# A change to a kernel

A Trainium2 kernel in Tile. Each change is traced through the code before it is run; then its result is given, and at the end why.

## The inputs

From the reference program:

~~~python
D_MODEL = 1024
BATCH = 1
SEQ = 1024
DEPTH = 1
PLE_DIM = 256
MIX_WIDTH = D_MODEL
POOL_WIDTH = MIX_WIDTH // 2
POOL_WINDOWS = (2, 4, 8, 16)
N_POOL_GROUPS = len(POOL_WINDOWS)
POOL_GROUP = POOL_WIDTH // N_POOL_GROUPS
HEAD_DIM = 64
ATTN_WIDTH = MIX_WIDTH - POOL_WIDTH
N_Q_HEADS = ATTN_WIDTH // HEAD_DIM
N_KV_HEADS = 2
GQA_GROUP = N_Q_HEADS // N_KV_HEADS
KV_WIDTH = N_KV_HEADS * HEAD_DIM
IN_WIDTH = POOL_WIDTH + ATTN_WIDTH + 2 * KV_WIDTH
WINDOW = 128
BLOCK = 128
D_FF = 4 * D_MODEL
LN_EPS = 1e-5
DEEPNORM_ALPHA = (2 * DEPTH) ** 0.25
DEEPNORM_BETA = (8 * DEPTH) ** -0.25
NEG_INF = -1e30
kernel_name = "hymba_pool_swa_deepnorm_layer"
_drawn_inputs = setup_inputs
def setup_inputs(seed: int = 0) -> dict:
    key = jax.random.key(seed)
    ks = jax.random.split(key, 16)
    f32 = jnp.float32
    def nrm(k, shape, std):
        return jax.random.normal(k, shape, f32) * std
    return {
        "x": nrm(ks[0], (BATCH, SEQ, D_MODEL), 1.0),
        "p": nrm(ks[1], (DEPTH, BATCH, SEQ, PLE_DIM), 1.0),
        "w_in": nrm(ks[2], (DEPTH, D_MODEL, IN_WIDTH), D_MODEL ** -0.5),
        "w_pool": nrm(ks[3], (DEPTH, N_POOL_GROUPS, POOL_GROUP, POOL_GROUP), POOL_GROUP ** -0.5),
        "pool_scale": 1.0 + nrm(ks[4], (DEPTH, POOL_WIDTH), 0.1),
        "attn_sinks": nrm(ks[5], (DEPTH, N_Q_HEADS), 0.5),
        "w_out": nrm(ks[6], (DEPTH, MIX_WIDTH, D_MODEL), MIX_WIDTH ** -0.5 * DEEPNORM_BETA),
        "ln1_g": 1.0 + nrm(ks[7], (DEPTH, D_MODEL), 0.05),
        "ln1_b": nrm(ks[8], (DEPTH, D_MODEL), 0.02),
        "w_ff1": nrm(ks[9], (DEPTH, D_MODEL, D_FF), D_MODEL ** -0.5),
        "w_ff2": nrm(ks[10], (DEPTH, D_FF, D_MODEL), D_FF ** -0.5 * DEEPNORM_BETA),
        "ln2_g": 1.0 + nrm(ks[11], (DEPTH, D_MODEL), 0.05),
        "ln2_b": nrm(ks[12], (DEPTH, D_MODEL), 0.02),
        "w_ple": nrm(ks[13], (DEPTH, PLE_DIM, D_MODEL), PLE_DIM ** -0.5),
        "w_ple_gate": nrm(ks[14], (DEPTH, D_MODEL, D_MODEL), D_MODEL ** -0.5),
        "b_ple_gate": nrm(ks[15], (DEPTH, D_MODEL), 0.02),
    }
def setup_inputs(seed=0):
    import zlib
    import numpy as np
    out = dict(_drawn_inputs(seed))
    spreads = {}
    factors = {'attn_sinks': 8.0, 'ln1_b': 3.163, 'ln2_b': 3.22, 'b_ple_gate': 8.0}
    for name, (base, spread) in spreads.items():
        noise = np.random.default_rng([zlib.crc32(name.encode()), seed]).standard_normal(out[name].shape)
        drawn = base * np.exp(spread * noise) if base else spread * noise
        out[name] = __import__('jax').numpy.asarray(drawn.astype(out[name].dtype))
    for name, factor in factors.items():
        out[name] = (out[name] * factor).astype(out[name].dtype)
    return out
~~~

## The kernel

This version passes the check below.

~~~python
import concourse.bass as bass
import concourse.tile as tile
from concourse import mybir
from concourse.masks import make_identity
from concourse._compat import with_exitstack
from contextlib import ExitStack
F32 = mybir.dt.float32
F32R = mybir.dt.float32r
AF = mybir.ActivationFunctionType
ALU = mybir.AluOpType
P = 128
D = 1024
S = 1024
HALF = 512
NT = S // P
NK = D // P
DFF = 4096
NPAIR = DFF // P // 2
NQUAD = NPAIR // 2
NH = 8
HD = 64
LN_EPS = 1e-5
ALPHA = 2.0 ** 0.25
WINDOWS = (2, 4, 8, 16)
PAD = 16
SLOPES = [2.0 ** -(h + 1) for h in range(NH)]
FIRST = ((2, 0, 1), (0, 0, 2), (1, 0, 2), (2, 1, 2), (0, 2, 4), (2, 2, 4), (1, 2, 4), (0, 4, 8), (2, 4, 6), (1, 4, 8), (2, 6, 8))
PRODUCTS = {
    1: (((0, 0, 1), (1, 1, 1)), ((0, 0, 1), (1, 1, 1)), ((0, 0, 1), (1, 1, 1))),
    2: (((1, 0, 1), (1, 1, 1)), ((0, 0, 1),), ((1, 0, 1), (1, 1, -1))),
    3: (((0, 0, 1),), ((0, 1, 1), (1, 1, -1)), ((0, 1, 1),)),
    4: (((1, 1, 1),), ((1, 0, 1), (0, 0, -1)), ((1, 0, 1),)),
    5: (((0, 0, 1), (0, 1, 1)), ((1, 1, 1),), ((0, 0, -1), (0, 1, 1))),
    6: (((1, 0, 1), (0, 0, -1)), ((0, 0, 1), (0, 1, 1)), ((1, 1, 1),)),
    7: (((0, 1, 1), (1, 1, -1)), ((1, 0, 1), (1, 1, 1)), ((0, 0, 1),)),
}
SEQUENCE = (1, 5, 4, 3, 7, 6, 2)
MERGE = {7: 4, 6: 3}
QORDER = (6, 7, 0, 1, 2, 3, 4, 5)
NKEEP = 2
STEPS = {
    "a11": ("11", "A", False),
    "s2": ("T2", "B", False),
    "s3": ("T3", "Y", False),
    "s1": ("T1", "Z", False),
    "a12": ("21", "A", True),
    "s4": ("22", "Z", True),
    "a22": ("T4", "Y", True),
}
BLOCK = {"a11": 0, "a12": 1, "a21": 2, "a22": 3}
NPRE = 8
AHEAD = 4
@with_exitstack
def layer(ctx, tc, xT, x, pT, w_in, w_pool, pscale, sinks, w_out, ln1, w1, w2, ln2, w_ple, w_gate, bgate, bias, rcount, out):
    nc = tc.nc
    PSUM = bass.MemoryType.PSUM
    cp = ctx.enter_context(tc.tile_pool(name="cp", bufs=1))
    sb = ctx.enter_context(tc.tile_pool(name="sb", bufs=1))
    uid = [0]
    def nm(s):
        uid[0] += 1
        return f"{s}_{uid[0]}"
    def big(shape, dt=F32R):
        return sb.tile(shape, dt, tag="c", bufs=6, name=nm("c"))
    def wt(shape, dt=F32R):
        return sb.tile(shape, dt, tag="w", bufs=2, name=nm("w"))
    def nat(shape, dt=F32):
        return sb.tile(shape, dt, tag="n", bufs=8, name=nm("n"))
    def stage(shape):
        return sb.tile(shape, F32, tag="st", bufs=2, name=nm("st"))
    def small(shape):
        return sb.tile(shape, F32, tag="sm", bufs=10, name=nm("sm"))
    def high(dst, src, scale=None):
        if scale is None:
            nc.scalar.copy(out=dst, in_=src)
        else:
            nc.scalar.mul(out=dst, in_=src, mul=scale)
    def low(eng, dst, src, hi):
        eng.tensor_tensor(out=dst, in0=src, in1=hi.bitcast(F32), op=ALU.subtract)
    def load_split(dst_h, dst_l, src, shape, eng, st=None):
        st = stage(shape) if st is None else st
        nc.sync.dma_start(out=st, in_=src)
        high(dst_h, st)
        low(eng, dst_l, st, dst_h)
    def mm3(o, ah, al, bh, bl, first, last, more=False):
        nc.tensor.matmul(o, ah, bh, start=first, stop=False, skip_group_check=more)
        nc.tensor.matmul(o, ah, bl, start=False, stop=False, skip_group_check=more)
        nc.tensor.matmul(o, al, bh, start=False, stop=last, skip_group_check=more)
    def add(o, a, b, op=ALU.add):
        nc.vector.tensor_tensor(out=o, in0=a, in1=b, op=op)
    ident = cp.tile([P, P], F32, name="ident")
    make_identity(nc, ident)
    mhalf = cp.tile([P, 1], F32, name="mhalf")
    nc.vector.memset(mhalf, -0.5)
    h_dram = [tc.dram_tile([P, D], F32, name=f"hd{n}") for n in range(NT)]
    f_dram = [tc.dram_tile([P, 2, 2, 2, HALF], F32, name=f"fd{q}") for q in range(NQUAD - NKEEP)]
    pa_ctx = ExitStack()
    pa = pa_ctx.enter_context(tc.tile_pool(name="pa", bufs=1))
    ps_ctx = ExitStack()
    ps = ps_ctx.enter_context(tc.tile_pool(name="ps", bufs=1, space=PSUM))
    def keep(shape, dt=F32R):
        return pa.tile(shape, dt, tag="k", bufs=3, name=nm("k"))
    def tmp(shape, dt=F32):
        return pa.tile(shape, dt, tag="tmp", bufs=1, name=nm("tmp"))
    def row(shape, dt=F32):
        return pa.tile(shape, dt, tag="h", bufs=6, name=nm("h"))
    def acc_ps():
        return ps.tile([P, HALF], F32, tag="mm", bufs=4, name=nm("mm"))
    def tr_ps():
        return ps.tile([P, 4, P], F32, tag="pt", bufs=2, name=nm("pt"))
    xs = [[big([P, 2, 4, HALF]) for _ in range(2)] for _ in range(2)]
    def load_x(t):
        for kp in range(4):
            d = xs[t][kp // 2][:, :, (kp % 2) * 2 : (kp % 2) * 2 + 2, :]
            load_split(d[:, 0], d[:, 1], xT[t, kp], None, nc.vector, nat([P, 2, HALF]))
    def z_mm(o, w, t, k):
        xk = xs[t][k // 4]
        mm3(o, w[:, 0, k, :], w[:, 1, k, :], xk[:, 0, k % 4, :], xk[:, 1, k % 4, :], k == 0, k == NK - 1)
    def z_tile(c, t):
        w = wt([P, 2, NK, P])
        load_split(w[:, 0], w[:, 1], w_in[c], [P, NK, P], nc.vector)
        o = acc_ps()
        for k in range(NK):
            z_mm(o, w, t, k)
        return o
    def z_first():
        w = [wt([P, 2, NK, P]) for _ in range(2)]
        raw = [stage([P, NK, P]) for _ in range(2)]
        xr = [nat([P, 2, HALF]) for _ in range(4)]
        def w_part(c, a, b):
            load_split(w[c][:, 0, a:b], w[c][:, 1, a:b], w_in[c, :, a:b], None, nc.vector, raw[c][:, a:b])
        def x_part(a, b):
            d = xs[0][a // 4][:, :, a % 4 : a % 4 + b - a, :]
            load_split(d[:, 0], d[:, 1], xT[0, a // 2, :, a % 2 : a % 2 + b - a, :], None, nc.vector, xr[a // 2][:, a % 2 : a % 2 + b - a])
        for c, a, b in FIRST:
            if c < 2:
                w_part(c, a, b)
            else:
                x_part(a, b)
        os = [acc_ps() for _ in range(2)]
        for k in range(NK):
            for c in range(2):
                z_mm(os[c], w[c], 0, k)
        return os
    KH = [None] * 2
    def keys(t, o):
        KH[t] = keep([P, 2, 2, HALF])
        for g in range(2):
            r = slice(g * HD, (g + 1) * HD)
            high(KH[t][0:HD, 0, g, :], o[r, :])
            high(KH[t][HD:P, 0, g, :], o[r, :])
            low(nc.vector, KH[t][0:HD, 1, g, :], o[r, :], KH[t][0:HD, 0, g, :])
            low(nc.vector, KH[t][HD:P, 1, g, :], o[r, :], KH[t][HD:P, 0, g, :])
    VV = [None]
    def values(t, o):
        if t == 0:
            VV[0] = keep([P, NT, 2, 2, HD])
        vt = row([P, HALF])
        nc.scalar.copy(out=vt, in_=o)
        pv = tr_ps()
        for b in range(4):
            nc.tensor.transpose(pv[:, b, :], vt[:, b * P : (b + 1) * P], ident)
        v4 = pv.rearrange("p b (g d) -> p b g d", g=2)
        dst = VV[0][:, 4 * t : 4 * t + 4]
        for g in range(2):
            high(dst[:, :, g, 0, :], v4[:, :, g, :])
            low(nc.vector, dst[:, :, g, 1, :], v4[:, :, g, :], dst[:, :, g, 0, :])
    QQ = [[None] * 4 for _ in range(2)]
    def queries(t, half):
        for j in (2 * half, 2 * half + 1):
            o = z_tile(2 + j, t)
            q = nat([P, 2, HALF], F32R)
            QQ[t][j] = q
            for i in range(2):
                r = slice(i * HD, (i + 1) * HD)
                sc = HD ** -0.5 / SLOPES[2 * j + i]
                high(q[0:HD, i, :], o[r, :], sc)
                nc.vector.scalar_tensor_tensor(
                    out=q[HD:P, i, :], in0=o[r, :], scalar=sc, in1=q[0:HD, i, :].bitcast(F32),
                    op0=ALU.mult, op1=ALU.subtract,
                )
    mixA = [None] * 2
    def attention(n):
        t, c = n // 4, (n % 4) * P
        yt = pa.tile([P, 4, P], F32, tag="y", bufs=2, name=nm("y"))
        lo = 0 if n else 1
        k0 = lo * P
        for g in range(2):
            e = pa.tile([P, 4, 2 * P + 1], F32, tag="e", bufs=2, name=nm("e"))
            st = small([P, 16])
            for j in range(2):
                s = ps.tile([P, 2, 2 * P], F32, tag="s", bufs=1, name=nm("s"))
                for i in range(2):
                    ql = QQ[t][2 * g + j][:, i, c : c + P]
                    if n % 4:
                        parts = [(slice(0, 2 * P), KH[t], c - P, 2 * P)]
                    elif n:
                        parts = [(slice(0, P), KH[t - 1], HALF - P, P), (slice(P, 2 * P), KH[t], c, P)]
                    else:
                        parts = [(slice(P, 2 * P), KH[t], c, P)]
                    for dst, kt, kk, kn in parts:
                        nc.tensor.matmul(s[:, i, dst], ql, kt[:, 0, g, kk : kk + kn], start=True, stop=False)
                        nc.tensor.matmul(s[:, i, dst], ql, kt[:, 1, g, kk : kk + kn], start=False, stop=True)
                for i in range(2):
                    h = 4 * g + 2 * j + i
                    nc.vector.tensor_tensor_reduce(
                        out=e[:, 2 * j + i, k0 : 2 * P], in0=s[:, i, k0 : 2 * P], in1=nd[:, k0 : 2 * P],
                        scale=SLOPES[h], scalar=sink_sb[:, h : h + 1], op0=ALU.add, op1=ALU.max,
                        accum_out=st[:, 2 * j + i : 2 * j + i + 1],
                    )
            nc.gpsimd.tensor_copy(out=e[:, :, 2 * P], in_=sink_sb[:, 4 * g : 4 * g + 4])
            nc.vector.tensor_scalar(out=st[:, 4:8], in0=st[:, 0:4], scalar1=-1.0, scalar2=None, op0=ALU.mult)
            for i in range(4):
                nc.scalar.activation(
                    out=e[:, i, k0 : 2 * P + 1], in_=e[:, i, k0 : 2 * P + 1], func=AF.Exp,
                    bias=st[:, 4 + i : 5 + i], scale=1.0, accum_out=st[:, 8 + i : 9 + i],
                )
            nc.vector.reciprocal(out=st[:, 12:16], in_=st[:, 8:12])
            for i in range(4):
                nc.vector.tensor_scalar(
                    out=e[:, i, k0 : 2 * P], in0=e[:, i, k0 : 2 * P], scalar1=st[:, 12 + i : 13 + i], scalar2=None, op0=ALU.mult
                )
            av = ps.tile([P, HALF], F32, tag="av", bufs=1, name=nm("av"))
            for kb in range(lo, 2):
                pt = tr_ps()
                for i in range(4):
                    nc.tensor.transpose(pt[:, i, :], e[:, i, kb * P : (kb + 1) * P], ident)
                pp = pa.tile([P, 2, 4, P], F32R, tag="pp", bufs=2, name=nm("pp"))
                high(pp[:, 0], pt)
                low(nc.vector, pp[:, 1], pt, pp[:, 0])
                blk = n - 1 + kb
                nc.tensor.matmul(av, VV[0][:, blk, g], pp[:, 0], start=(kb == lo), stop=False)
                nc.tensor.matmul(av, VV[0][:, blk, g], pp[:, 1], start=False, stop=(kb == 1))
            yl = pa.tile([P, HALF], F32, tag="yl", bufs=1, name=nm("yl"))
            nc.scalar.copy(out=yl[0:HD], in_=av[HD:P, :])
            nc.vector.tensor_tensor(
                out=yt[g * HD : (g + 1) * HD].rearrange("p a b -> p (a b)"), in0=av[0:HD, :], in1=yl[0:HD], op=ALU.add
            )
        if n % 4 == 0:
            mixA[t] = big([P, 2, 4, HALF])
        m = mixA[t]
        high(m[:, 0, :, c : c + P], yt)
        low(nc.gpsimd, m[:, 1, :, c : c + P], yt, m[:, 0, :, c : c + P])
    mixP = [None] * 2
    wp = pa.tile([P, 2, 4, P], F32R, name="wp")
    halo = pa.tile([P, 4, PAD], F32, name="halo")
    nc.gpsimd.memset(halo, 0.0)
    steps = [(gi, t) for t in range(2) for gi in (3, 2, 1, 0)]
    ahead = []
    def pooling(n):
        for _ in range(n):
            while steps and len(ahead) < 2:
                gi, t = steps.pop(0)
                ahead.append((gi, t, z_tile(6 + gi, t)))
            pool_group(*ahead.pop(0))
    def pool_group(gi, t, o):
        win = WINDOWS[gi]
        u = row([P, PAD + HALF])
        nc.gpsimd.tensor_copy(out=u[:, 0:PAD], in_=halo[:, gi, :])
        nc.scalar.copy(out=u[:, PAD:], in_=o)
        if t == 0:
            nc.gpsimd.tensor_copy(out=halo[:, gi, :], in_=u[:, HALF : HALF + PAD])
        sums = [row([P, PAD + HALF]) for _ in range(2)]
        cur, a, side = 1, u, 0
        while cur < win:
            d0 = 2 * cur - 1
            b = sums[side]
            nc.gpsimd.tensor_tensor(out=b[:, d0:], in0=a[:, d0:], in1=a[:, d0 - cur : PAD + HALF - cur], op=ALU.add)
            a, side, cur = b, 1 - side, 2 * cur
        dd = sums[side][:, PAD:]
        nc.vector.scalar_tensor_tensor(
            out=dd, in0=a[:, PAD:], scalar=1.0 / win, in1=u[:, PAD:], op0=ALU.mult, op1=ALU.subtract
        )
        if t == 0:
            f = win - 1
            nc.gpsimd.tensor_tensor(out=dd[:, 0:f], in0=a[:, PAD : PAD + f], in1=rc[:, 0:f], op=ALU.mult)
            nc.gpsimd.tensor_tensor(out=dd[:, 0:f], in0=dd[:, 0:f], in1=u[:, PAD : PAD + f], op=ALU.subtract)
        dT = tmp([P, 2, HALF], F32R)
        high(dT[:, 0], dd)
        low(nc.gpsimd, dT[:, 1], dd, dT[:, 0])
        y = acc_ps()
        mm3(y, wp[:, 0, gi, :], wp[:, 1, gi, :], dT[:, 0], dT[:, 1], True, True)
        if mixP[t] is None:
            mixP[t] = big([P, 2, 4, HALF])
        m = mixP[t]
        high(m[:, 0, gi, :], y, psc[:, gi : gi + 1])
        nc.vector.scalar_tensor_tensor(
            out=m[:, 1, gi, :], in0=y, scalar=psc[:, gi : gi + 1], in1=m[:, 0, gi, :].bitcast(F32),
            op0=ALU.mult, op1=ALU.subtract,
        )
    first = z_first()
    keys(0, first[0])
    sink_sb = pa.tile([P, NH], F32, name="sink_sb")
    nc.sync.dma_start(out=sink_sb, in_=sinks.partition_broadcast(P))
    psc = pa.tile([P, 4], F32, name="psc")
    nc.sync.dma_start(out=psc, in_=pscale)
    rc = pa.tile([P, PAD], F32, name="rc")
    nc.sync.dma_start(out=rc, in_=rcount.partition_broadcast(P))
    nd = pa.tile([P, 2 * P], F32, name="nd")
    nc.sync.dma_start(out=nd, in_=bias)
    values(0, first[1])
    hn = [None] * NT
    def layer_norm(y, gb, plus):
        st = small([P, 2, 6])
        for i in range(2):
            nc.vector.bn_stats(out=st[:, i, :], in_=y[:, i * HALF : (i + 1) * HALF])
        mv = small([P, 8])
        nc.vector.bn_aggr(out=mv[:, 0:2], in_=st.rearrange("p a b -> p (a b)"))
        v, r0, e, r, m = (mv[:, i : i + 1] for i in range(2, 7))
        nc.vector.tensor_scalar(out=v, in0=mv[:, 1:2], scalar1=LN_EPS, scalar2=None, op0=ALU.add)
        nc.gpsimd.tensor_tensor(out=r0, in0=v, in1=mhalf, op=ALU.pow)
        nc.vector.scalar_tensor_tensor(out=e, in0=r0, scalar=v, in1=r0, op0=ALU.mult, op1=ALU.mult)
        nc.vector.tensor_scalar(out=e, in0=e, scalar1=-0.5, scalar2=1.5, op0=ALU.mult, op1=ALU.add)
        nc.vector.tensor_tensor(out=r, in0=r0, in1=e, op=ALU.mult)
        nc.vector.tensor_scalar(out=m, in0=mv[:, 0:1], scalar1=-1.0, scalar2=None, op0=ALU.mult)
        nc.scalar.activation(out=y, in_=y, func=AF.Identity, bias=m, scale=1.0)
        nc.vector.scalar_tensor_tensor(out=y, in0=y, scalar=r, in1=gb[0], op0=ALU.mult, op1=ALU.mult)
        for i in range(2):
            cs = slice(i * HALF, (i + 1) * HALF)
            plus[i].tensor_tensor(out=y[:, cs], in0=y[:, cs], in1=gb[1][:, cs], op=ALU.add)
    def transposed(y, j, pt):
        for k in range(4):
            kt = 4 * j + k
            nc.tensor.transpose(pt[:, k, :], y[:, kt * P : (kt + 1) * P], ident)
        return pt
    def out_load(dst, dh, kk, st):
        load_split(dst[:, 0], dst[:, 1], w_out[dh, kk], None, nc.gpsimd, st)
    def out_mm(o, n, k, w):
        m = (mixP if k < 4 else mixA)[n // 4]
        c = (n % 4) * P
        mm3(o, m[:, 0, k % 4, c : c + P], m[:, 1, k % 4, c : c + P], w[:, 0, k % 2, :], w[:, 1, k % 2, :], k == 0, k == NK - 1)
    def residual(n, dh, o):
        v = hn[n][:, dh * HALF : (dh + 1) * HALF]
        nc.vector.scalar_tensor_tensor(out=v, in0=v, scalar=ALPHA, in1=o, op0=ALU.mult, op1=ALU.add)
    def out_left(t, staging):
        blocks = range(4 * t, 4 * t + 4)
        for n in blocks:
            hn[n] = nat([P, D])
            nc.sync.dma_start(out=hn[n], in_=x[n * P : (n + 1) * P, :])
        os = [acc_ps() for _ in blocks]
        for k in range(NK):
            if k % 2 == 0:
                w = wt([P, 2, 2, HALF])
                out_load(w, 0, k // 2, staging())
            for n in blocks:
                out_mm(os[n % 4], n, k, w)
        for n in blocks:
            residual(n, 0, os[n % 4])
    wo = []
    def out_right(n):
        o = acc_ps()
        for k in range(NK):
            out_mm(o, n, k, wo[k // 4][:, k // 2 % 2])
        residual(n, 1, o)
    queries(0, 0)
    load_x(1)
    queries(0, 1)
    for n in range(4):
        attention(n)
    queries(1, 0)
    load_split(wp[:, 0], wp[:, 1], w_pool, [P, 4, P], nc.gpsimd)
    pooling(1)
    keys(1, z_tile(0, 1))
    pooling(2)
    queries(1, 1)
    values(1, z_tile(1, 1))
    attention(4)
    pooling(1)
    attention(5)
    pooling(1)
    attention(6)
    pooling(3)
    attention(7)
    pa_ctx.close()
    p1 = ctx.enter_context(tc.tile_pool(name="p1", bufs=1, reuse_waits="tile"))
    def temp(shape=(P, HALF)):
        return p1.tile(list(shape), F32, tag="t", bufs=6, name=nm("t"))
    def part(shape=(P, 2, 4, P), dt=F32R):
        return p1.tile(list(shape), dt, tag="ws", bufs=6, name=nm("ws"))
    def wide(tag, shape, dt):
        return p1.tile(shape, dt, tag=tag, bufs=1, name=nm(tag))
    X = {}
    raw = [None] * 4
    def split_to(name, c, src, eng):
        cs = slice(c * P, (c + 1) * P)
        dh = X[name][:, 0, :, cs]
        high(dh, src)
        low(eng, X[name][:, 1, :, cs], src, dh)
    def tr_av():
        return ps.tile([P, 4, P], F32, tag="av", bufs=1, name=nm("av"))
    def norm1(n):
        t, c = n // 4, n % 4
        layer_norm(hn[n], gb1, (nc.gpsimd, nc.gpsimd))
        a = transposed(hn[n], 0, tr_ps())
        b = transposed(hn[n], 1, tr_av())
        if t == 0:
            raw[c] = nat([P, 2, 4, P])
            nc.scalar.copy(out=raw[c][:, 0], in_=a)
            split_to("11", c, a, nc.vector)
            nc.scalar.copy(out=raw[c][:, 1], in_=b)
            split_to("21", c, b, nc.vector)
        else:
            r12, t1, t2 = (temp((P, 4, P)) for _ in range(3))
            nc.scalar.copy(out=r12, in_=a)
            add(t1, a, raw[c][:, 0], ALU.subtract)
            add(t2, b, t1, ALU.subtract)
            split_to("22", c, b, nc.vector)
            add(r12, b, r12, ALU.subtract)
            split_to("T1", c, t1, nc.gpsimd)
            split_to("T2", c, t2, nc.gpsimd)
            split_to("T3", c, r12, nc.vector)
            nc.gpsimd.tensor_tensor(out=t2, in0=raw[c][:, 1], in1=t2, op=ALU.subtract)
            split_to("T4", c, t2, nc.gpsimd)
        nc.scalar.mul(out=hn[n], in_=hn[n], mul=ALPHA)
        nc.gpsimd.dma_start(out=h_dram[n], in_=hn[n])
    def w_split(src):
        s = part()
        high(s[:, 0], src)
        low(nc.vector, s[:, 1], src, s[:, 0])
        return s
    def prod(o, s, name, more=False):
        xb = X[name]
        for k in range(4):
            mm3(o, s[:, 0, k, :], s[:, 1, k, :], xb[:, 0, k, :], xb[:, 1, k, :], k == 0 and not more, k == 3, more)
    def relu2(dst, src):
        nc.scalar.activation(out=dst, in_=src, func=AF.Relu)
        nc.scalar.activation(out=dst, in_=dst, func=AF.Square)
    def early(p):
        r = wt([P, 2, 4, P], F32)
        nc.sync.dma_start(out=r, in_=w1[p, :, 0:2])
        s = [w_split(r[:, i]) for i in range(2)]
        o = acc_ps()
        prod(o, s[0], "11")
        nc.scalar.copy(out=pre[:, p], in_=o)
        def rest():
            prod(o, s[1], "21", True)
            v = temp()
            relu2(v, o)
            nc.gpsimd.dma_start(out=f_dram[p // 2][:, 0, 0, p % 2], in_=v)
        return rest
    out_left(0, lambda: stage([P, 2, HALF]))
    for j in range(2):
        w = big([P, 2, 2, 2, HALF])
        for i in range(2):
            out_load(w[:, i], 1, 2 * j + i, stage([P, 2, HALF]))
        wo.append(w)
    gb1 = [stage([P, D]) for _ in range(2)]
    for j in range(2):
        nc.sync.dma_start(out=gb1[j], in_=ln1[j].partition_broadcast(P))
    for n in range(4):
        out_right(n)
    X["11"], X["21"] = (big([P, 2, 4, HALF]) for _ in range(2))
    for n in range(4):
        norm1(n)
    out_left(1, lambda: part((P, 2, HALF), F32))
    for n in range(4, NT):
        out_right(n)
    pre = wide("pre", [P, NPRE, HALF], F32)
    X["22"] = wide("x7", [P, 2, 4, HALF], F32R)
    for name in ("T1", "T2", "T3", "T4"):
        X[name] = big([P, 2, 4, HALF])
    rest = early(0)
    for p in range(1, NPRE + 1):
        if p % 2 and p // 2 < 4:
            norm1(4 + p // 2)
        after = early(p) if p < NPRE else None
        rest()
        rest = after
    ps_ctx.close()
    pf = ctx.enter_context(tc.tile_pool(name="pf", bufs=1, space=PSUM, reuse_waits="tile"))
    def bank(shape=(P, HALF)):
        return pf.tile(list(shape), F32, tag="f", bufs=8, name=nm("f"))
    raws, sums = {}, {}
    def source(p, name):
        if p not in raws:
            raws[p] = wt([P, 4, 4, P], F32)
            nc.sync.dma_start(out=raws[p], in_=w1[p])
        r = raws[p]
        if name in BLOCK:
            return r[:, BLOCK[name]]
        if name == "s2":
            sums[p] = stage([P, 2, 4, P])
            add(sums[p][:, 0], r[:, 2], r[:, 3])
            add(sums[p][:, 1], sums[p][:, 0], r[:, 0], ALU.subtract)
        elif name == "s3":
            add(r[:, 2], r[:, 0], r[:, 2], ALU.subtract)
            return r[:, 2]
        elif name == "s4":
            add(sums[p][:, 1], r[:, 1], sums[p][:, 1], ALU.subtract)
        return sums[p][:, 0 if name == "s1" else 1]
    FF = {}
    def hidden_block(p, m, n, make):
        key = (p // 2, m, n)
        if key not in FF:
            FF[key] = nat([P, 2, HALF])
        dst = FF[key][:, p % 2, :]
        make(dst)
        if p % 2 and p // 2 < NQUAD - NKEEP:
            nc.gpsimd.dma_start(out=f_dram[p // 2][:, m, n], in_=FF[key])
    B, U = {}, {}
    def square_sum(u, o):
        def make(dst):
            add(dst, u, o)
            relu2(dst, dst)
        return make
    def square_sum_v(u, o):
        def make(dst):
            add(dst, u, o)
            nc.vector.scalar_tensor_tensor(out=dst, in0=dst, scalar=0.0, in1=dst, op0=ALU.max, op1=ALU.mult)
        return make
    def finish(p, name):
        if name == "a11":
            U[p, 1] = temp()
            nc.scalar.copy(out=U[p, 1], in_=B[p, "A"])
        elif name == "s2":
            U[p, 2] = temp()
            add(U[p, 2], pre[:, p] if p < NPRE else U[p, 1], B[p, "B"])
        elif name == "s3":
            U[p, 3] = temp()
            add(U[p, 3], U[p, 2], B[p, "Y"])
        elif name == "s1":
            hidden_block(p, 1, 1, square_sum(U[p, 3], B[p, "Z"]))
        elif name == "a12":
            hidden_block(p, 0, 0, lambda dst: relu2(dst, B[p, "A"]))
        elif name == "a22":
            hidden_block(p, 1, 0, square_sum(U[p, 2], B[p, "Y"]))
        else:
            hidden_block(p, 0, 1, square_sum_v(U[p, 2], B[p, "Z"]))
    order = []
    for p in range(NPAIR - 2):
        order += [(p, name) for name in STEPS if p >= NPRE or name not in ("a11", "a12")]
    for name in STEPS:
        order += [(p, name) for p in (NPAIR - 2, NPAIR - 1)]
    ready = {}
    for i in range(len(order) + AHEAD):
        if i < len(order):
            ready[i] = w_split(source(*order[i]))
        if i < AHEAD:
            continue
        p, name = order[i - AHEAD]
        xb, where, more = STEPS[name]
        if not more:
            B[p, where] = bank()
        prod(B[p, where], ready.pop(i - AHEAD), xb, more)
        finish(p, name)
    def incoming(shape=(P, 2, HALF)):
        return part(shape, F32)
    hidden = {}
    def hid(q, t, k):
        return hidden[q][:, k, t] if q in hidden else FF[q, k, t]
    SIGN = {1: ALU.add, -1: ALU.subtract}
    units = [(i, q) for i in SEQUENCE for q in QORDER]
    blocks, operands = {}, {}
    right = wide("x7", [P, 2, 2, 2, HALF], F32R)
    def fetch(u):
        i, q = units[u]
        tb = PRODUCTS[i][1]
        first = incoming()
        nc.sync.dma_start(out=first, in_=w2[q, tb[0][0], tb[0][1]])
        blocks[u] = [first]
        if len(tb) == 2:
            src = w2[q, tb[1][0], tb[1][1]]
            if tb[1][2] == 1:
                nc.gpsimd.dma_start(out=first, in_=src, accum_op=ALU.add)
            else:
                second = incoming()
                nc.sync.dma_start(out=second, in_=src)
                blocks[u].append(second)
    def split2(s, src):
        high(s[:, 0], src)
        low(nc.vector, s[:, 1], src, s[:, 0])
        return s
    def prepare(u):
        i, q = units[u]
        ta = PRODUCTS[i][0]
        a = hid(q, *ta[0][:2])
        if len(ta) == 2:
            sa = stage([P, 2, HALF])
            eng = nc.gpsimd if i in (6, 2) else nc.vector
            eng.tensor_tensor(out=sa, in0=a, in1=hid(q, *ta[1][:2]), op=SIGN[ta[1][2]])
            a = sa
        b = blocks[u]
        if len(b) == 2:
            add(b[0], b[0], b[1], ALU.subtract)
        operands[u] = split2(wt([P, 2, 2, HALF]), a), split2(right[:, u % 2], b[0])
    def multiply(u, banks):
        i, q = units[u]
        a, b = operands.pop(u)
        first, last, more = q == QORDER[0], q == QORDER[-1], i in MERGE
        for r in range(2):
            for c in range(4):
                cs = slice(c * P, (c + 1) * P)
                mm3(banks[c], a[:, 0, r, cs], a[:, 1, r, cs], b[:, 0, r, :], b[:, 1, r, :], first and r == 0 and not more, last and r == 1, more)
    acc = []
    def gather(i, c, bk):
        copies = {}
        for t, dh, sign in PRODUCTS[i][2]:
            n, cs = 4 * t + c, slice(dh * HALF, (dh + 1) * HALF)
            if i in (7, 6, 2):
                add(acc[n][:, cs], acc[n][:, cs], bk, SIGN[sign])
                continue
            if sign not in copies:
                copies[sign] = temp()
                high(copies[sign], bk, None if sign == 1 else -1.0)
            nc.gpsimd.dma_start(out=h_dram[n][:, cs], in_=copies[sign], accum_op=ALU.add)
    gates = {}
    def gate_load(j):
        if j == 0:
            gates["b"] = nat([P, D])
            nc.sync.dma_start(out=gates["b"], in_=bgate.partition_broadcast(P))
        w = gates[j] = big([P, 2, 2, D])
        src = w_gate[2 * j * P :] if j < 4 else (w_ple, pT)[j - 4]
        for k in range(2):
            load_split(w[:, 0, k], w[:, 1, k], src[k * P : (k + 1) * P, :], None, nc.vector, incoming((P, D)))
    def gate_in(n):
        h2 = wt([P, 2, NK, P])
        for j in range(2):
            pt = transposed(acc[n], j, bank((P, 4, P)))
            dh = h2[:, 0, 4 * j : 4 * j + 4, :]
            high(dh, pt)
            low(nc.vector, h2[:, 1, 4 * j : 4 * j + 4, :], pt, dh)
        return h2
    def norm2(n):
        layer_norm(acc[n], gb2, (nc.gpsimd, nc.vector))
    for u in range(3):
        fetch(u)
    prepare(0)
    banks_of, pending = {}, []
    for u, (i, q) in enumerate(units):
        k = QORDER.index(q)
        if u < NQUAD - NKEEP:
            hidden[u] = big([P, 2, 2, 2, HALF], F32)
            nc.sync.dma_start(out=hidden[u], in_=f_dram[u])
        if u + 3 < len(units):
            fetch(u + 3)
        if u + 1 < len(units):
            prepare(u + 1)
        if k == 0:
            banks_of[i] = banks_of[MERGE[i]] if i in MERGE else [bank() for _ in range(4)]
        if i == 2 and k == 7:
            h2s = [gate_in(0)]
        multiply(u, banks_of[i])
        if i != 2 or k >= 5:
            for _ in range(2):
                if pending:
                    pending.pop(0)()
        if k == 7:
            pending += [lambda c=c, i=i: gather(i, c, banks_of[i][c]) for c in range(4)]
        if i == 7 and k == 3:
            quarter = wide("pre", [P, 4, D], F32)
            for n in range(4):
                acc.append(quarter[:, n])
                nc.sync.dma_start(out=acc[n], in_=h_dram[n])
        if i == 6:
            if k == 0:
                gb2 = [incoming((P, D)) for _ in range(2)]
                for j in range(2):
                    nc.sync.dma_start(out=gb2[j], in_=ln2[j].partition_broadcast(P))
            if k in (2, 4, 6):
                norm2(k // 2 - 1)
        if i == 2:
            if k == 0:
                norm2(3)
            if k == 2:
                for n in range(4, NT):
                    acc.append(nat([P, D]))
                    nc.sync.dma_start(out=acc[n], in_=h_dram[n])
            if k >= 2:
                gate_load(k - 2)
    for piece in pending:
        piece()
    b3, wl, pTs = gates["b"], gates[4], gates[5]
    for n in range(4, NT):
        norm2(n)
    for n in range(NT):
        if n + 1 < NT:
            h2s.append(gate_in(n + 1))
        h2 = h2s[n]
        cols = [slice(0, HALF), slice(HALF, D)] if n < NT - 1 else [slice(0, HALF), slice(HALF, HALF + HALF // 2), slice(HALF + HALF // 2, D)]
        def ple(cs):
            o = bank()[:, 0 : cs.stop - cs.start]
            for k in range(2):
                pk = pTs[:, :, k, n * P : (n + 1) * P]
                mm3(o, pk[:, 0], pk[:, 1], wl[:, 0, k, cs], wl[:, 1, k, cs], k == 0, k == 1)
            return o
        def gate(cs):
            o = bank()[:, 0 : cs.stop - cs.start]
            for k in range(NK):
                w = gates[k // 2]
                mm3(o, h2[:, 0, k, :], h2[:, 1, k, :], w[:, 0, k % 2, cs], w[:, 1, k % 2, cs], k == 0, k == NK - 1)
            return o
        def result(cs, gt, pl):
            sg = temp()[:, 0 : cs.stop - cs.start]
            nc.vector.tensor_tensor(out=sg, in0=b3[:, cs], in1=gt, op=ALU.add)
            nc.scalar.activation(out=sg, in_=sg, func=AF.Sigmoid)
            nc.vector.tensor_tensor(out=sg, in0=sg, in1=pl, op=ALU.mult)
            nc.vector.tensor_tensor(out=sg, in0=sg, in1=acc[n][:, cs], op=ALU.add)
            nc.sync.dma_start(out=out[n * P : (n + 1) * P, cs], in_=sg)
        if n == 0:
            gts = [gate(cs) for cs in cols]
            for cs, gt in zip(cols, gts):
                result(cs, gt, ple(cs))
        else:
            for cs in cols:
                pl = ple(cs)
                result(cs, gate(cs), pl)
_NAMES = ["xT", "x", "pT", "w_in", "w_pool", "pscale", "sinks", "w_out", "ln1", "w1", "w2", "ln2", "w_ple", "w_gate", "bgate", "bias", "rcount"]
def _layout(x, p, w_in, w_pool, pool_scale, attn_sinks, w_out, ln1_g, ln1_b, w_ff1, w_ff2, ln2_g, ln2_b, w_ple, w_ple_gate, b_ple_gate):
    import numpy as np
    x, p, w_in, w_pool, w_out, w_ff1, w_ff2, w_ple, w_ple_gate = (np.asarray(a) for a in (x, p, w_in, w_pool, w_out, w_ff1, w_ff2, w_ple, w_ple_gate))
    xT = x[0].T.reshape(4, 2, P, 2, HALF).transpose(3, 0, 2, 1, 4)
    win = w_in[0].reshape(NK, P, 10, P).transpose(2, 1, 0, 3)[[8, 9, 4, 5, 6, 7, 0, 1, 2, 3]]
    wpool = w_pool[0].transpose(1, 0, 2)
    psc = np.asarray(pool_scale)[0].reshape(4, P).T
    rows = np.concatenate([np.arange(512)] + [512 + h * HD + np.arange(HD) for i in range(4) for h in (i, 4 + i)])
    wo = w_out[0][rows].reshape(4, 2, P, 2, HALF).transpose(3, 0, 2, 1, 4)
    w1 = w_ff1[0].reshape(2, 4, P, NPAIR, 2, P).transpose(3, 2, 4, 0, 1, 5).reshape(NPAIR, P, 4, 4, P)
    w2 = w_ff2[0].reshape(NQUAD, 2, 2, P, 2, HALF).transpose(0, 2, 4, 3, 1, 5)
    dist = np.arange(P)[:, None] + P - np.arange(2 * P)[None, :]
    band = (dist >= 0) & (dist < P)
    bias = np.where(band, -dist, -1e33).astype(np.float32)
    rcount = (1.0 / np.arange(1, PAD + 1)).astype(np.float32)
    return {
        "xT": xT, "x": x[0], "pT": p[0, 0].T, "w_in": win, "w_pool": wpool, "pscale": psc, "sinks": np.asarray(attn_sinks)[0],
        "w_out": wo, "ln1": np.stack([np.asarray(ln1_g)[0], np.asarray(ln1_b)[0]]), "w1": w1, "w2": w2,
        "ln2": np.stack([np.asarray(ln2_g)[0], np.asarray(ln2_b)[0]]), "w_ple": w_ple[0], "w_gate": w_ple_gate[0],
        "bgate": np.asarray(b_ple_gate)[0], "bias": bias, "rcount": rcount,
    }
def kernel(**inputs):
    import numpy as np
    import concourse.bacc as bacc
    from concourse.bass_utils import run_bass_kernel_spmd
    nc = bacc.Bacc("TRN2", target_bir_lowering=False, num_devices=1, dynamic_dma_scratch_size=1024)
    arrays, args = {}, []
    laid = _layout(**inputs)
    for name in _NAMES:
        a = np.ascontiguousarray(laid[name])
        arrays[f"in_{name}"] = a
        args.append(nc.dram_tensor(f"in_{name}", a.shape, mybir.dt.from_np(a.dtype), kind="ExternalInput").ap())
    out = nc.dram_tensor("out_0", (S, D), F32, kind="ExternalOutput").ap()
    with tile.TileContext(nc, schedule_with_timeline_sim=True) as tc:
        layer(tc, *args, out)
    r = run_bass_kernel_spmd(nc, [arrays], core_ids=[0])
    return r.results[0]["out_0"].reshape(1, S, D)
~~~

## The check

Each version is built for the chip and then run in the instruction-level simulator with its race detector on. The run must end, and the outputs must be finite and agree with the reference within bounds. A version can fail by a data race, a semaphore race, a deadlock, NaN or inf, wrong values, a read of memory that it has not written, or a refusal by the build. The simulator fills memory that was never written with NaN and refuses most reads of bytes that still belong to an earlier tile. Tile gives a tile its slot at its first write; tiles of one tag take their slots in the order in which the code first writes them, while other ready work may be reordered; a deadlock over slots is found when the kernel is built. The race detector takes semaphore waits and drains, with what follows from them, as order. Queue order serves between TensorE's matmuls and transposes, except in the row-tile case below; on another engine it does not order a compute instruction's write after an earlier compute instruction's read, whatever the distance. It also counts as data races, when nothing orders them, two engines on one PSUM bank and 32-partition quadrant, reads included; two matmuls from different row tiles of one tiling mode into one bank and quadrant; and two Pool instructions in which different Q7 cores both read or both write the same 16 partitions, the cores being counted from each operand's start partition. A wait on an engine's compute instruction covers its earlier compute instructions. Most reads of SBUF or PSUM bytes last written under another tensor's name are refused, padding included.

## Change 1, to the kernel above

~~~diff
--- before.py
+++ after.py
@@ -70,6 +70,10 @@
         return sb.tile(shape, F32, tag="st", bufs=2, name=nm("st"))
     def small(shape):
         return sb.tile(shape, F32, tag="sm", bufs=10, name=nm("sm"))
+    nat([P, D])
+    stage([P, D])
+    wt([P, 2, NK, P])
+    small([P, 16])
     def high(dst, src, scale=None):
         if scale is None:
             nc.scalar.copy(out=dst, in_=src)
@@ -334,9 +338,6 @@
         nc.vector.scalar_tensor_tensor(out=v, in0=v, scalar=ALPHA, in1=o, op0=ALU.mult, op1=ALU.add)
     def out_left(t, staging):
         blocks = range(4 * t, 4 * t + 4)
-        for n in blocks:
-            hn[n] = nat([P, D])
-            nc.sync.dma_start(out=hn[n], in_=x[n * P : (n + 1) * P, :])
         os = [acc_ps() for _ in blocks]
         for k in range(NK):
             if k % 2 == 0:
@@ -344,7 +345,12 @@
                 out_load(w, 0, k // 2, staging())
             for n in blocks:
                 out_mm(os[n % 4], n, k, w)
-        for n in blocks:
+        return os
+    def residual_left(t, os):
+        for n in range(4 * t, 4 * t + 4):
+            hn[n] = nat([P, D])
+            nc.sync.dma_start(out=hn[n], in_=x[n * P : (n + 1) * P, :])
+        for n in range(4 * t, 4 * t + 4):
             residual(n, 0, os[n % 4])
     wo = []
     def out_right(n):
@@ -438,7 +444,7 @@
             relu2(v, o)
             nc.gpsimd.dma_start(out=f_dram[p // 2][:, 0, 0, p % 2], in_=v)
         return rest
-    out_left(0, lambda: stage([P, 2, HALF]))
+    residual_left(0, out_left(0, lambda: stage([P, 2, HALF])))
     for j in range(2):
         w = big([P, 2, 2, 2, HALF])
         for i in range(2):
@@ -450,9 +456,10 @@
     for n in range(4):
         out_right(n)
     X["11"], X["21"] = (big([P, 2, 4, HALF]) for _ in range(2))
+    os = out_left(1, lambda: part((P, 2, HALF), F32))
     for n in range(4):
         norm1(n)
-    out_left(1, lambda: part((P, 2, HALF), F32))
+    residual_left(1, os)
     for n in range(4, NT):
         out_right(n)
     pre = wide("pre", [P, NPRE, HALF], F32)
@@ -531,27 +538,10 @@
         order += [(p, name) for name in STEPS if p >= NPRE or name not in ("a11", "a12")]
     for name in STEPS:
         order += [(p, name) for p in (NPAIR - 2, NPAIR - 1)]
-    ready = {}
-    for i in range(len(order) + AHEAD):
-        if i < len(order):
-            ready[i] = w_split(source(*order[i]))
-        if i < AHEAD:
-            continue
-        p, name = order[i - AHEAD]
-        xb, where, more = STEPS[name]
-        if not more:
-            B[p, where] = bank()
-        prod(B[p, where], ready.pop(i - AHEAD), xb, more)
-        finish(p, name)
     def incoming(shape=(P, 2, HALF)):
         return part(shape, F32)
-    hidden = {}
-    def hid(q, t, k):
-        return hidden[q][:, k, t] if q in hidden else FF[q, k, t]
-    SIGN = {1: ALU.add, -1: ALU.subtract}
     units = [(i, q) for i in SEQUENCE for q in QORDER]
     blocks, operands = {}, {}
-    right = wide("x7", [P, 2, 2, 2, HALF], F32R)
     def fetch(u):
         i, q = units[u]
         tb = PRODUCTS[i][1]
@@ -566,6 +556,26 @@
                 second = incoming()
                 nc.sync.dma_start(out=second, in_=src)
                 blocks[u].append(second)
+    ready = {}
+    for i in range(len(order) + AHEAD):
+        if i == len(order) - 3:
+            fetch(0)
+            fetch(1)
+        if i < len(order):
+            ready[i] = w_split(source(*order[i]))
+        if i < AHEAD:
+            continue
+        p, name = order[i - AHEAD]
+        xb, where, more = STEPS[name]
+        if not more:
+            B[p, where] = bank()
+        prod(B[p, where], ready.pop(i - AHEAD), xb, more)
+        finish(p, name)
+    hidden = {}
+    def hid(q, t, k):
+        return hidden[q][:, k, t] if q in hidden else FF[q, k, t]
+    SIGN = {1: ALU.add, -1: ALU.subtract}
+    left, right = (wide(tag, [P, 2, 2, 2, HALF], F32R) for tag in ("pre", "x7"))
     def split2(s, src):
         high(s[:, 0], src)
         low(nc.vector, s[:, 1], src, s[:, 0])
@@ -582,7 +592,7 @@
         b = blocks[u]
         if len(b) == 2:
             add(b[0], b[0], b[1], ALU.subtract)
-        operands[u] = split2(wt([P, 2, 2, HALF]), a), split2(right[:, u % 2], b[0])
+        operands[u] = split2(left[:, u % 2], a), split2(right[:, u % 2], b[0])
     def multiply(u, banks):
         i, q = units[u]
         a, b = operands.pop(u)
@@ -596,7 +606,7 @@
         copies = {}
         for t, dh, sign in PRODUCTS[i][2]:
             n, cs = 4 * t + c, slice(dh * HALF, (dh + 1) * HALF)
-            if i in (7, 6, 2):
+            if t == 0 or i in (6, 2):
                 add(acc[n][:, cs], acc[n][:, cs], bk, SIGN[sign])
                 continue
             if sign not in copies:
@@ -622,8 +632,7 @@
         return h2
     def norm2(n):
         layer_norm(acc[n], gb2, (nc.gpsimd, nc.vector))
-    for u in range(3):
-        fetch(u)
+    fetch(2)
     prepare(0)
     banks_of, pending = {}, []
     for u, (i, q) in enumerate(units):
@@ -631,6 +640,12 @@
         if u < NQUAD - NKEEP:
             hidden[u] = big([P, 2, 2, 2, HALF], F32)
             nc.sync.dma_start(out=hidden[u], in_=f_dram[u])
+        if u == 3:
+            for j in range(2):
+                pair = wt([P, 2, D], F32)
+                for n in (2 * j, 2 * j + 1):
+                    acc.append(pair[:, n % 2])
+                    nc.sync.dma_start(out=acc[n], in_=h_dram[n])
         if u + 3 < len(units):
             fetch(u + 3)
         if u + 1 < len(units):
@@ -646,11 +661,6 @@
                     pending.pop(0)()
         if k == 7:
             pending += [lambda c=c, i=i: gather(i, c, banks_of[i][c]) for c in range(4)]
-        if i == 7 and k == 3:
-            quarter = wide("pre", [P, 4, D], F32)
-            for n in range(4):
-                acc.append(quarter[:, n])
-                nc.sync.dma_start(out=acc[n], in_=h_dram[n])
         if i == 6:
             if k == 0:
                 gb2 = [incoming((P, D)) for _ in range(2)]
~~~

### Trace

1. Hunks in order.
- Top of the kernel: four tiles are named and dropped: `nat([P, D])`, `stage([P, D])`, `wt([P, 2, NK, P])`, `small([P, 16])` (tags n, st, w, sm).
- `out_left` no longer loads `hn` and returns `os`. `residual_left` takes nat tiles, loads x and adds.
- The first call is wrapped. The second `out_left(1, ...)` moves ahead of `norm1(0..3)`, with its residual behind them (tags mm, ws, w, n).
- `units`, `blocks` and `fetch` stand before the FF1 loop, and `fetch(0)`, `fetch(1)` run inside it at `i == len(order) - 3` (tag ws).
- `left` takes tag pre and `right` keeps x7. `prepare` writes `left[:, u % 2]` instead of a wt tile.
- `gather` adds into `acc` for `t == 0` in every product.
- Only `fetch(2)` remains before `prepare(0)`.
- At `u == 3`, two `wt([P, 2, D], F32)` tiles become `acc[0..3]`, loaded from `h_dram`.
- The `quarter` tile at i == 7, k == 3 goes.

2. Dropped tiles: do they occupy slots? A slot is given at first write, and no line writes them. Sizes per partition are nat 4 KiB, stage 4 KiB and wt 2*8*128*4 = 8 KiB, all shapes that these tags already carry. No slot and no size changes.

3. `out_left(0)`: four mm banks fill, then `hn[0..3]` are loaded and `residual` reads `os[n % 4]`. The nat tag has 8 slots, and its eight `QQ` tiles are last read in attention(0..7), so four free without any dependence on `os`. The residual still comes before `out_right(0..3)`, which needs mm banks. Closed.

4. `out_left(1)` before `norm1(0)`: do banks collide? It takes all four mm banks after `out_right(0..3)` has released them through `residual(n, 1, o)`. `norm1` uses `tr_ps` (tag pt) and `tr_av` (tag av), not mm. The operands `mixP[1]` and `mixA[1]` are in c. The six c tiles are mixP and mixA for both halves and two `wo`; X["11"] and X["21"] take slots of mixP[0] and mixA[0], whose last readers are `out_right(0..3)`, issued before. Staging is ws and the weights use wt, with no long-lived wt tile there.

5. nat in this stretch: hn[0..3] plus raw[0..3] make 8. hn[4..7] come in `residual_left(1, os)`, after `norm1(3)` has ended in `nc.gpsimd.dma_start(out=h_dram[n], in_=hn[n])`. Their slots come free from hn[0..3], and nothing in norm1(0..3) needs a mm bank. This closes too. The name `os` at layer level is local inside `out_left` and `z_first`, so nothing is captured wrongly.

6. Early fetch: can ws (6 slots) lock? At i = len-3, `ready` holds i-4..i-1, four tiles. Product 1 has `((0, 0, 1), (1, 1, 1))`, both signs positive, so each fetch takes one tile with an accumulate: 4 + 2 = 6. The next `w_split` must wait for tile i-4, whose `prod` stands later in the code. That `prod` needs its own operand, X and a bank, none of them derived from tile i. Ready work may be reordered, so the matmuls run and the slot frees. The same holds for len-2 and len-1. Slower, not circular.

7. `fetch` names: `units`, `blocks`, `incoming` and `PRODUCTS` all exist before the call, and `i` inside `fetch` is local. The accumulating DMA into `first` follows a plain write of the same tile. The Trainium skill's DMA page says that an accumulate must wait for the earlier DMA's semaphore; Tile tracks the write-write pair and emits that wait.

8. `left`: `[P, 2, 2, 2, HALF]` is 8*512*4 = 16 KiB, and `pre` `[P, 8, 512]` is also 16 KiB. The last reader of `pre` is `finish(7, "s2")`, long before. `left[:, u % 2]` alternates: prepare(u+1) writes one half while multiply(u) reads the other, and multiply(u-1) last read the half being written. Each shape is [P, 2, 2, HALF], as `split2` and `multiply` index it. Nobody else takes tag pre, as `quarter` is removed.

9. acc at u == 3: which wt slots? FF1 `raws` used w with two slots; the last ones, p = 14 and 15, are released after their last `w_split`. `prepare` uses none now. Pair 0 (acc[0], acc[1]) takes one slot and pair 1 (acc[2], acc[3]) the other, 2*1024*4 = 8 KiB each, which fits. Values: `gather` for product 1 begins after u == 7, so acc[0..3] exist. Rows t == 0 receive every product through `add`. Rows t == 1 go to h_dram for 1, 5, 4, 3, 7, and acc[4..7] are loaded at i == 2, k == 2. The sums are complete: product 7 contributes `(0, 0, 1)`, to t == 0 only, and its gather ends in early product 6, before `norm2(0)` at k == 2.

10. Who else asks for w after u == 3? `gate_in` is untouched and says `h2 = wt([P, 2, NK, P])`. It runs first at `if i == 2 and k == 7: h2s = [gate_in(0)]`. The tag is `tag="w", bufs=2`, and both slots are held by the pairs. Question: can pair 0 or pair 1 be released before h2 of n = 0 is written?

11. Last readers of pair 0: `result` for n = 0 and n = 1, with `in1=acc[n][:, cs]`. For n = 0 the order is `gts = [gate(cs) ...]`, then `result(cs, gt, ple(cs))`. `sg` first takes `gt`, and the add of `acc[0]` reads that same `sg`, so it depends on `gate`. `gate` reads `h2[:, 0, k, :]`, the tile whose first write, `high(dh, pt)`, waits for a w slot. So h2(0) waits for pair 0's release, that for result(0) and result(1), result(0) for gate(0), and gate(0) for h2(0).

12. Pair 1 offers no way out: acc[2] and acc[3] are read by result(2) and result(3), which need h2(2) and h2(3), later tiles of the same tag that are first written after h2(0). No line rebinds or copies acc[0..3], since the later `acc.append(nat([P, D]))` adds only 4..7. Reordering cannot help because every edge is a true data edge or a slot release. In the version before, acc[0..3] lived in tag pre, and w served only operands that died at once.

13. Forecast. Steps 2 to 9 leave no race, stale read or wrong sum. Steps 10 to 12 give a cycle over the two slots of tag w that exists on every schedule, and the builder meets it while it allocates slots, before any simulation. A deadlock found at build time is expected.

Verdict before the run: it deadlocks (chance of passing: 3 in 100).

### Result

The version deadlocked.

~~~text
DeadlockException: Deadlock detected!
Tile w_877_6858 (needed by I-6864, InstTensorCopy from kernel.py::79) is waiting for a slot of tag 'w' of pool 'sb' (bufs=2); all of that tag's slots are held by w_717_4971, w_718_4974.
If the tiles on a line above must be live at the same time, raise bufs= for their tag or give some of them another tag.
  line 751, in kernel: with tile.TileContext(nc, schedule_with_timeline_sim=True) as tc:
~~~

## Trying a fix

Steps 10 to 12 already found this fault. Tile w_877_6858 is the `h2` of `gate_in(0)`, written by the copy in `high`; w_717_4971 and w_718_4974 are the two `pair` tiles, filling `bufs=2` of tag w. A repair must give `h2` storage outside w; `left` has two idle halves of its size.

~~~diff
--- before.py
+++ after.py
@@ -624,10 +624,10 @@
             load_split(w[:, 0, k], w[:, 1, k], src[k * P : (k + 1) * P, :], None, nc.vector, incoming((P, D)))
     def gate_in(n):
-        h2 = wt([P, 2, NK, P])
+        h2 = left[:, n % 2].rearrange("p a b (c d) -> p a b c d", c=4)
         for j in range(2):
             pt = transposed(acc[n], j, bank((P, 4, P)))
-            dh = h2[:, 0, 4 * j : 4 * j + 4, :]
+            dh = h2[:, 0, j]
             high(dh, pt)
-            low(nc.vector, h2[:, 1, 4 * j : 4 * j + 4, :], pt, dh)
+            low(nc.vector, h2[:, 1, j], pt, dh)
         return h2
     def norm2(n):
@@ -698,5 +698,5 @@
             for k in range(NK):
                 w = gates[k // 2]
-                mm3(o, h2[:, 0, k, :], h2[:, 1, k, :], w[:, 0, k % 2, cs], w[:, 1, k % 2, cs], k == 0, k == NK - 1)
+                mm3(o, h2[:, 0, k // 4, k % 4, :], h2[:, 1, k // 4, k % 4, :], w[:, 0, k % 2, cs], w[:, 1, k % 2, cs], k == 0, k == NK - 1)
             return o
         def result(cs, gt, pl):
~~~

No tile asks for tag w after the pairs, so the cycle is gone and no space is added. `gate_in(0)` writes half 0 of `left`, last read by `multiply(54)`, while unit 55 reads half 1; later tiles alternate behind the gate that read the same half. The view keeps the byte layout of `h2`. What remains is a hidden fault, perhaps in the slots of ws or c in the tail, or a view that the build refuses; both look unlikely. Chance of passing: 84 in 100.

The patched version passed the check.

The run confirms that the build no longer stops over tag w and that the check passes; the patched version was not run on a chip. The patch cures the fault and keeps every hunk of the change. No run tested its hunks alone. "A repair must give `h2` storage outside w" is too strong: the message also allows more slots for the tag, or another tag for the pairs, where space permits. "`left` has two idle halves" is false: `multiply(55)` still has to read half 1. So the first h2 tile in that half, `gate_in(1)`, follows `multiply(55)`, not "the gate that read the same half".

## Why change 1 failed

A slot is given back only after the last use of its tile. When all slots of a tag are held and every holder's last use depends on the tile that waits for one, none can come free. The rule comes from how tags share slots, and the build stops on it. Before the change acc[0..3] lay in tag pre, so no tile in w was read by `result`. The patch writes h2 into halves of `left`: it asks for no slot, and each half's earlier reads do not depend on the new h2.

On a chip. The build stops while the instructions are being ordered, so no program exists and nothing reaches a chip.

The trace in hindsight. The forecast was right. Steps 10 to 12 decided it.

Step 9 is false in "Rows t == 0 receive every product": by the third entries of `PRODUCTS`, only the gathers of 1, 5, 3 and 7 add to those rows, that of 7 with product 4 already in its banks by `MERGE`; products 6 and 2 never reach them. It is also false in "Rows t == 1 go to h_dram for 1, 5, 4, 3, 7": of these, only 1 and 4 have t == 1. Its conclusion that the t == 0 sums are complete before `norm2(0)` holds.

Step 12 is false in "w served only operands that died at once": in the version before, w also held each h2 through its `gate`, with h2(n + 1) made before it.

The first build stopped before any simulation. The patched version ran with these hunks in place and passed, so no race or wrong value was left for the check to find.

To carry over. When long-lived tiles are moved into a tag with few slots, list every later request for that tag and check that, whenever all slots are held, at least one holder's last use does not depend on the tile being requested.
